# A change to a kernel

A Trainium2 kernel in raw Bass. Each change is traced through the code before it is run; then its result is given, and at the end why.

## The inputs

From the reference program:

~~~python
D_MODEL = 1024
BATCH = 1
SEQ = 256
DEPTH = 1
CHUNK = 64
Q_BLOCK = 128
SB_HEADS = 8
SB_HEAD_DIM = 64
SB_WIDTH = SB_HEADS * SB_HEAD_DIM
RW_HEADS = 8
RW_HEAD_DIM = 64
RW_WIDTH = RW_HEADS * RW_HEAD_DIM
W_LORA = 64
A_LORA = 64
G_LORA = 128
GN_EPS = RW_HEAD_DIM * 1e-5
N_BRANCH = 2
SB_COLS = 3 * SB_WIDTH
RW_COLS = 3 * RW_WIDTH + W_LORA + A_LORA + G_LORA
GATE_COLS = N_BRANCH * D_MODEL
IN_COLS = SB_COLS + RW_COLS + GATE_COLS
D_FF = ((8 * D_MODEL + 3 * 256 - 1) // (3 * 256)) * 256
RMS_EPS = 1e-6
MEM_LEN = 256
ATT_WIDTH = D_MODEL // 2
HEAD_DIM = 64
N_ATT_HEADS = ATT_WIDTH // HEAD_DIM
CONV_WIDTH = D_MODEL - ATT_WIDTH
CONV_K = 3
DILATED_PATTERNS = ((128, 1), (512, 4), (2048, 16))
N_MEM_HEADS = 4
MEM_HEAD_DIM = D_MODEL // N_MEM_HEADS
D_FF_2 = 4 * D_MODEL
NORM_EPS = 1e-6
NEG_INF = -1e30
IN_COLS_2 = 3 * ATT_WIDTH + 3 * CONV_WIDTH
_drawn_inputs = setup_inputs
def setup_inputs(seed=0):
    out = dict(first_inputs(seed))
    for name, value in second_inputs(seed + 1).items():
        if name != "x":
            out[name + "_2"] = value
    return out
def setup_inputs(seed=0):
    import zlib
    import numpy as np
    out = dict(_drawn_inputs(seed))
    spreads = {}
    factors = {'lnx_b': 4.558,
     'g_mix_2': 6.088,
     'g_attn_out_2': 8.0,
     'g_conv_out_2': 8.0,
     'g_xattn_2': 8.0,
     'g_mem_2': 8.0,
     'g_mlp_2': 7.439,
     'g_final_2': 2.725}
    for name, (base, spread) in spreads.items():
        noise = np.random.default_rng([zlib.crc32(name.encode()), seed]).standard_normal(out[name].shape)
        drawn = base * np.exp(spread * noise) if base else spread * noise
        out[name] = __import__('jax').numpy.asarray(drawn.astype(out[name].dtype))
    for name, factor in factors.items():
        out[name] = (out[name] * factor).astype(out[name].dtype)
    return out
~~~

## The kernel

This version passes the check below. Parts that the changes do not touch are left out, as marked.

~~~python
import concourse.bass as bass
from concourse import mybir
from contextlib import ExitStack
import numpy as np
P = 128
SEQ = 256
NT = SEQ // P
D = 1024
KD = D // P
HW = 512
NPAIR = HW // P
HD = 64
NH = HW // HD
# ... lines 14 to 70 left out
def block_kernel(nc, A, out, dbg=None):
# ... lines 72 to 79 left out
    with ctx:
# ... lines 81 to 83 left out
        def sem(name):
            if name not in sems:
                sems[name] = ctx.enter_context(nc.semaphore(name))
            return sems[name]
# ... lines 88 to 94 left out
        XR = 85
# ... lines 96 to 104 left out
        rw = at("rw", W + 24, [P, 14, SEQ])
        eP = at("eP", W + 38, [P, NPAIR, SEQ])
        eN = at("eN", W + 42, [P, NPAIR, SEQ])
        eX = at("eX", W + 46, [P, NPAIR, SEQ])
        kk = at("kk", W + 50, [P, NPAIR, SEQ])
# ... lines 110 to 125 left out
        XT = at("XT", W + 54, [P, 2, NH, HD])
        Tm = at("Tm", W + 58, [P, 2, NH, HD])
        TT = at("TT", W + 62, [P, 2, NH, HD])
        Gm = at("Gm", W + 66, [P, 2, NH, HD])
        at_ = at("a_tok", W + 94, [P, NT, HW])
        AK = at("AK", XR, [P, 2, NH, HD])
        vt_ = at("v_tok", W + 46, [P, NT, HW])
        WT = at("WT", W + 54, [P, 2, NT, NPAIR, HD])
        AV = at("AV", W + 66, [P, 2, NH, HD])
        U0 = at("U0", W + 58, [P, 2, NH, HD])
        kt_ = at("k_tok", XR, [P, NT, HW])
        RK = at("RK", W + 66, [P, 2, NH, HD])
        bt_ = at("b_tok", W + 94, [P, NT, HW])
# ... lines 139 to 207 left out
        PS = ctx.enter_context(nc.psum_tensor("PS", [P, 8 * 512], f32))
        def bank(b):
            return PS[:, b * 512:(b + 1) * 512]
        def C(name):
            a, b = CCOL[name]
            return cst[:, a:b]
        def M(name):
            a, b = CCOL[name]
            return msk[:, a:b]
# ... lines 217 to 227 left out
        def halves(ap, v, second):
            m = 2 ** v
            return ap.rearrange("p (a b) -> p a b", b=2 * m)[:, :, second * m:(second + 1) * m]
# ... lines 231 to 280 left out
        EARLY = {0: UNIT // 4, 1: UNIT // 2}
# ... lines 282 to 340 left out
        def _(pe):
            def mm(o, l, r, start, stop, **kw):
                return nc.tensor.matmul(o, l, r, start=start, stop=stop, **kw)
# ... lines 344 to 350 left out
            def by_feature(u, hi, lo, b, st=None, between=None, later=0, amidst=None):
# ... lines 352 to 370 left out
                if u in EARLY:
                    for k in range(kt):
                        if k * n % EARLY[u] == 0:
                            part = k * n // EARLY[u] + 1
                            if between and part > 1:
                                between(part)
                            if part * EARLY[u] < UNIT:
                                pe.wait_ge(sem(f"part_split{u}"), part)
# ... lines 379 to 402 left out
            def by_token(u, hi, lo, k0, b, first, end, later=0, between=None):
# ... lines 404 to 411 left out
                for k, t, c in steps:
                    ts = slice(t * P, (t + 1) * P)
                    o = bank(b[t * nc_ + c] if isinstance(b, tuple) else b + t * nc_ + c)
# ... lines 415 to 431 left out
            def turn_in(st, src, t, f, place):
                b, c = place(f)
                o = b * 512 + c * SEQ + t * P
                last = nc.tensor.transpose(PS[:, o:o + P], src[:, t, f * P:(f + 1) * P], C("ident"))
# ... lines 436 to 471 left out
            def scale_row(st, b):
                pe.wait_ge(norm_sem(st, "dg"), nth(st, "dg", 1))
                sts = ("mem", "n2") if st == "n2" else (st,)
                for n, s_ in enumerate(sts):
                    for t in range(NT):
                        last = mm(PS[:, b * 512 + n * SEQ + t * P:b * 512 + n * SEQ + (t + 1) * P], one[:], dg[s_][:, t, :], True, True)
# ... lines 478 to 486 left out
            for i, u in enumerate(U_RW):
                if i >= 3:
                    pe.wait_ge(sem("out_evac"), i - 2)
                by_feature(u, xh, xl, RW_BANK[i], None if i else "n1", (lambda part: scale_row("n1", 2)) if i == 1 else None)
                if i == 2:
                    pe.wait_ge(sem("lora_in"), 1)
                    pe.wait_ge(sem("lora_loaded"), 32)
                    for j in range(NPAIR):
                        mm(PS[:, 4 * 512 + j * SEQ:4 * 512 + (j + 1) * SEQ], lora[0:HD, j * P:(j + 1) * P],
                           rw[0:HD, 12, :], True, True)
                    for j in range(NPAIR):
                        last = mm(PS[:, 6 * 512 + j * SEQ:6 * 512 + (j + 1) * SEQ], lora[HD:P, j * P:(j + 1) * P],
                                  rw[HD:P, 12, :], True, True)
                    last.then_inc(sem("lora_out"), 1)
                if i == 4:
# ... lines 502 to 504 left out
                    for j in range(NPAIR):
                        last = mm(PS[0:NH, 4 * 512:4 * 512 + SEQ], C("gather")[:, NH * j:NH * (j + 1)], kq[:, j, :], j == 0,
                                  j == NPAIR - 1)
                    last.then_inc(sem("kk_ss"), 1)
            for i, u in enumerate(U_QK):
                pe.wait_ge(sem("out_evac"), i + 6)
                by_feature(u, xh, xl, (i + 7) % 2)
                if i == 0:
                    pe.wait_ge(sem("kk_rs"), 1)
                    for j in range(NPAIR):
                        last = mm(PS[:, 4 * 512 + j * SEQ:4 * 512 + (j + 1) * SEQ], C("spread")[0:NH, j * P:(j + 1) * P], krs[:],
                                  True, True)
                    last.then_inc(sem("kk_spread"), 1)
            for i, u in enumerate(U_V):
                by_token(u, xh, xl, 4 * i, 2, i == 0, i == 1)
                if i == 0:
                    pe.wait_ge(sem("kk_unit"), 1)
                    pe.wait_ge(sem("gup_loaded"), 16)
                    for j in range(NPAIR):
                        mm(PS[:, 4 * 512 + j * SEQ:4 * 512 + (j + 1) * SEQ], gup[:, j * P:(j + 1) * P], rw[:, 13, :], True, True)
                    pe.wait_ge(sem("rkk"), 1)
                    for j in range(NPAIR):
                        last = mm(PS[:, 6 * 512 + j * SEQ:6 * 512 + (j + 1) * SEQ], C("blockones"), rkk[:, j, :], True, True)
                    last.then_inc(sem("bonus_mm"), 1)
            def half(n):
                return slice(HD * n, HD * n + HD)
            def head(h):
                return slice(HD * h, HD * h + HD)
            def tokens(src, j0, done, crossed=False):
                for tt in range(NT):
                    for j in range(NPAIR):
                        if crossed and tt == 1:
                            for c in range(2):
                                last = mm(PS[half(1 - c), (2 + tt) * 512 + j * P:(2 + tt) * 512 + (j + 1) * P],
                                          src[:, j0 + j, P + c * CHUNK:P + (c + 1) * CHUNK], C("ident"), True, True)
                            continue
                        last = nc.tensor.transpose(PS[:, (2 + tt) * 512 + j * P:(2 + tt) * 512 + (j + 1) * P],
                                                   src[:, j0 + j, tt * P:(tt + 1) * P], C("ident"))
                last.then_inc(sem(done), 1)
            def pairs(l, r, done, b=2, crossed=False):
                for tt in range(NT):
                    for j in range(NPAIR):
                        for c in range(2):
                            ts = slice(tt * P + c * CHUNK, tt * P + (c + 1) * CHUNK)
                            at0 = ((c if crossed else c ^ tt) * NPAIR + j) * HD
                            to = half(c ^ tt if crossed else c)
                            for e in range(2):
                                last = mm(PS[to, (b + e) * 512 + at0:(b + e) * 512 + at0 + HD], l[half(e), j, ts],
                                          r[half(e), j, ts], True, True)
                last.then_inc(sem(done), 1)
            TURN = ((0, 0), (1, 1), (0, 1), (1, 0))
            def out_of(lhs, rhs):
                for s_ in range(NH):
                    for c, tt in TURN:
                        yield c, tt, s_, half(c ^ tt), 2 + c, lhs(c, tt, s_), rhs(c, tt, s_)
            def back_to(lhs, rhs):
                for s_ in range(NH):
# ... lines 562 to 588 stand in the diff
            def before(i):
# ... lines 590 to 605 stand in the diff
                            j, e = h // 2, h % 2
                            for c in range(2):
                                g = c ^ tt
# ... lines 609 to 653 stand in the diff
            pe.wait_ge(sem("gn_pre"), 1)
            def gate_unit(i):
                before(i)
                pe.wait_ge(sem("out_evac"), i + 10)
                by_feature(U_G[i], xh, xl, (i + 11) % 2, None, lambda f: amid(i))
                behind(i)
            for p_ in range(NPAIR):
                if p_ == 0:
                    pe.wait_ge(sem("out_evac"), 11)
                else:
                    pe.wait_ge(sem("sb_arg_read"), p_)
                for e in range(2):
                    mm(PS[:, (4 + e) * 512:(4 + e) * 512 + SEQ], sk[half(e), p_, 0:P], sq[half(e), p_, :], True, False, skip_group_check=True)
                for e in range(2):
                    last = mm(PS[:, (4 + e) * 512 + SEQ:(4 + e) * 512 + 384], sk[half(e), p_, P:SEQ], sq[half(e), p_, P:SEQ], False, True,
                              skip_group_check=True)
                last.then_inc(sem("sb_z"), 1)
                gate_unit(2 * p_)
                pe.wait_ge(sem("sb_lf"), p_ + 1)
                for e in range(2):
                    mm(PS[:, (4 + e) * 512:(4 + e) * 512 + 384], C("tri"), st2[:, e, :], False, False, skip_group_check=True)
                for e in range(2):
                    last = mm(PS[:, (4 + e) * 512 + P:(4 + e) * 512 + SEQ], C("ones"), st2[:, e, SEQ:384], False, True, skip_group_check=True)
# ... lines 677 to 682 stand in the diff
                for e in range(2):
                    last = mm(PS[half(e), ob + P:ob + SEQ], sv[:, 1, head(2 * p_ + e)], st4[:, e, SEQ:384], False, True, skip_group_check=True)
                last.then_inc(sem("sb_o"), 1)
            def place(g):
                return g // 2, g % 2, (g // 2) ^ (g % 2)
            def state_part(g):
                tt, c, x = place(g)
                pe.wait_ge(sem("state"), g)
                for j in range(NPAIR):
                    for e in range(2):
                        o = e * 512 + j * HD
                        last = mm(PS[half(c), o:o + HD], WT[half(e), x, tt, j, :], St[half(e), g, j, :], True, True)
                last.then_inc(sem("u_mm"), 1)
            def state_values(g):
                tt, c, x = place(g)
                for j in range(NPAIR):
                    for e in range(2):
                        o = (2 + g % 2) * 512 + j * HD
                        mm(PS[half(e), o:o + HD], kt_[half(c), tt, head(2 * j + e)], vt_[half(c), tt, head(2 * j + e)], j == 0, False,
                           skip_group_check=True)
            def state_rest(g):
# ... lines 704 to 707 left out
                for j in range(NPAIR):
                    for e in range(2):
                        o = (2 + g % 2) * 512 + j * HD
                        last = mm(PS[half(e), o:o + HD], bt_[half(c), tt, head(2 * j + e)], u[half(c), x, 4 * e + j, :], False,
                                  j == NPAIR - 1, skip_group_check=True)
                last.then_inc(sem("ds_mm"), 1)
            def y_at(tt, c, e, j):
                o = ((4, 6)[tt] + c) * 512 + j * CHUNK
                return PS[half(e), o:o + CHUNK]
            def y_values(tt):
                for c in range(2):
                    for j in range(NPAIR):
                        for e in range(2):
                            last = mm(y_at(tt, c, e, j), vt_[half(c), tt, head(2 * j + e)], RK[half(c), c ^ tt, 4 * e + j, :],
                                      j == 0, False, skip_group_check=True)
                last.then_inc(sem("y_values"), 1)
            def y_state(g):
                tt, c, x = place(g)
                pe.wait_ge(sem("y_values"), tt + 1)
                for j in range(NPAIR):
                    for e in range(2):
                        last = mm(y_at(tt, c, e, j), St[half(e), g, j, :], eP[half(e), j, g * CHUNK:(g + 1) * CHUNK], False, False,
                                  skip_group_check=True)
                last.then_inc(sem("y_states"), 1)
            def y_rest(g):
# ... lines 733 to 736 left out
                for j in range(NPAIR):
                    for e in range(2):
                        last = mm(y_at(tt, c, e, j), u[half(c), x, 4 * e + j, :], RB[half(c), x, 4 * e + j, :], False,
                                  j == NPAIR - 1, skip_group_check=True)
                last.then_inc(sem("y_mm"), 1)
            def y_sum(tt):
                pe.wait_ge(sem("y_evac"), tt + 1)
                for j in range(NPAIR):
                    last = mm(PS[:, (5 - tt) * 512 + j * P:(5 - tt) * 512 + (j + 1) * P], C("blockones"), yT[:, j, tt * P:(tt + 1) * P], True, True)
                last.then_inc(sem("y_sum"), 1)
            def y_squares(tt):
                pe.wait_ge(sem("y_sq"), tt + 1)
                for j in range(NPAIR):
                    last = mm(PS[0:NH, (5 - tt) * 512:(5 - tt) * 512 + P], C("gather")[:, NH * j:NH * (j + 1)], yq[:, j, :], j == 0, j == NPAIR - 1)
                last.then_inc(sem("y_ss"), 1)
            def y_spread(tt):
                pe.wait_ge(sem("y_rs"), tt + 1)
                for j in range(NPAIR):
# ... lines 755 to 761 stand in the diff
            pe.wait_ge(sem("out_evac"), 19)
            state_part(1)
            pe.wait_ge(sem("pair_ready"), 6)
            y_values(0)
            state_rest(1)
            y_state(1)
            y_rest(0)
            y_rest(1)
            state_part(2)
            state_values(2)
# ... lines 772 to 835 left out
            def turn(h):
# ... lines 837 to 841 left out
                for c in range(3):
                    b = (2 + h % 2) * 512 + c * P
                    last = nc.tensor.transpose(PS[:, b:b + P], dp[h % 2][:, c * P:(c + 1) * P], C("ident"))
                last.then_inc(sem("d_T"), 1)
            def head_out(h):
                pe.wait_ge(sem("d_q"), h + 1)
                hs = slice(h * HD, (h + 1) * HD)
                mm(bank(6)[:, hs], dq[h % 2][:, 0:P], v2[:, 0, hs], True, True)
                mm(bank(7)[:, hs], dq[h % 2][:, P:SEQ], v2[:, 0, hs], True, False)
                mm(bank(7)[:, hs], dq[h % 2][:, SEQ:384], v2[:, 1, hs], False, True).then_inc(sem("d_o"), 1)
# ... lines 852 to 880 left out
            for j in range(NPAIR):
                last = mm(PS[:, 2 * 512:2 * 512 + SEQ], C("ones"), cv[:, 1, j, :], j == 0, j == NPAIR - 1)
# ... lines 883 to 909 left out
            def weights_T(h):
# ... lines 911 to 913 left out
                for mt in range(NT):
                    for t in range(NT):
                        b = (4 + h % 2) * 512 + mt * SEQ + t * P
                        last = nc.tensor.transpose(PS[:, b:b + P], mp[h % 2][:, t, mt * P:(mt + 1) * P], C("ident"))
# ... lines 918 to 970 left out
        def _(pool):
# ... lines 972 to 975 left out
            def wide(name):
                return M(name).unsqueeze(1).broadcast_to([P, 2 * NH, HD])
            pool.wait_ge(sem("pair_ready"), 2)
            nc.gpsimd.tensor_tensor(flat(TT), flat(TT), wide("eye"), ALU.add).then_inc(sem("tt_ready"), 1)
            pool.wait_ge(sem("pair_ready"), 3)
            nc.gpsimd.tensor_tensor(flat(Tm), flat(Tm), wide("eye"), ALU.add).then_inc(sem("t_ready"), 1)
        @block.scalar
        def _(act):
            chain = [0]
            def A_(o, i, f, **kw):
                return nc.scalar.activation(o, i, f, **kw)
# ... lines 987 to 990 left out
            def hi(u, n=0, step=0):
# ... lines 992 to 996 left out
                A_(whi[u % RING][:], raw[u % RING][:], ACT.Copy).then_inc(sem("hi_done"), 1)
# ... lines 998 to 1031 left out
            def row_out(st, dst, b, n=SEQ):
                act.wait_ge(norm_sem(st, "row"), nth(st, "row", 1))
                A_(dst, PS[:, b * 512:b * 512 + n], ACT.Copy).then_inc(norm_sem(st, "rs"), 1)
            def round_T(st, g, dst, f0, fs, place, last_of):
                for f in fs:
                    act.wait_ge(norm_sem(st, "T"), nth(st, "T", last_of(f) + 1))
                    b, c = place(f)
                    A_(dst[:, f0 + f, :], PS[:, b * 512 + c * SEQ:b * 512 + (c + 1) * SEQ], ACT.Copy, scale=par_col(g, f)) \
# ... lines 1040 to 1045 left out
            def hi_part(u, q):
                w = EARLY[u]
                whole = (q + 1) * w == UNIT
                A_(whi[u][:, q * w:(q + 1) * w], raw[u][:, q * w:(q + 1) * w], ACT.Copy) \
# ... lines 1050 to 1065 left out
            for i, u in enumerate(U_RW):
                if i != 1:
                    after(u)
                else:
                    act.wait_ge(sem("mixed"), 1)
                    A_(rw[0:HD, 12, :], rw[0:HD, 12, :], ACT.Tanh)
                    A_(rw[:, 13, :], rw[:, 13, :], ACT.Sigmoid).then_inc(sem("lora_in"), 1)
# ... lines 1073 to 1087 left out
            A_(eP[:], cs[:], ACT.Exp, scale=-c0)
            A_(eN[:], cs[:], ACT.Exp, scale=c0)
            A_(eX[:], sg[:], ACT.Exp, scale=-c0).then_inc(sem("decays"), 1)
            for u in U_QK:
                hi(u + RING)
            hi(U_V[0] + RING)
            after(U_V[1])
            act.wait_ge(norm_sem("n1", "dg"), nth("n1", "dg", 1))
            for t in range(NT):
                A_(sv[:, t, :], bank(2 + t), ACT.Copy, scale=col(NORM["n1"] + 4 + t)).then_inc(sem("sv_ready"), 1)
            def bank_pair(dst, given, n_, done):
                act.wait_ge(sem(given), n_)
                flat = dst[:].rearrange("p a n -> p (a n)") if len(dst.shape) == 3 else (
                    dst[:].rearrange("p x s t -> p (x s t)") if len(dst.shape) == 4 else dst[:].rearrange("p c a j t -> p (c a j t)"))
# ... lines 1102 to 1107 stand in the diff
                    last = A_(gates[:, f, :], gates[:, f, :], ACT.Sigmoid, bias=par_col("b_gate", f))
                last.then_inc(sem("gates_ready"), 1)
            for p_ in range(NPAIR):
                act.wait_ge(sem("sb_z"), p_ + 1)
                if p_:
                    act.wait_ge(sem("sb_lf"), p_)
                link(A_(st1[:], PS[:, 4 * 512:6 * 512].rearrange("p (e n) -> p e n", e=2)[:, :, 0:384], ACT.Abs))
# ... lines 1115 to 1142 stand in the diff
                A_(sboh[:, 2 * j:2 * j + 2, :], bank(6 + j).rearrange("p (f t) -> p f t", f=2), ACT.Copy).then_inc(sem("sbo_hi"), 1)
            def y_square(tt):
                act.wait_ge(sem("yc_ready"), tt + 1)
                A_(yq[:], yc[:, :, tt * P:(tt + 1) * P], ACT.Square).then_inc(sem("y_sq"), 1)
            def y_root(tt):
                act.wait_ge(sem("y_ss"), tt + 1)
                A_(grs[:, tt * P:(tt + 1) * P], PS[0:NH, (5 - tt) * 512:(5 - tt) * 512 + P], ACT.Sqrt, scale=1.0 / HD,
                   bias=small[0:NH, GEPS:GEPS + 1]).then_inc(sem("y_sd"), 1)
            def y_round(tt):
                act.wait_ge(sem("y_done"), tt + 1)
                A_(rwoh[:, :, tt * P:(tt + 1) * P], yc[:, :, tt * P:(tt + 1) * P], ACT.Copy).then_inc(sem("rwo_hi"), 1)
            def y_out(tt):
                for c in range(2):
                    g = 2 * tt + c
                    act.wait_ge(sem("y_mm"), g + 1)
                    last = A_(yT[:, :, g * CHUNK:(g + 1) * CHUNK],
                              bank((4, 6)[tt] + c)[:, 0:NPAIR * HD].rearrange("p (j t) -> p j t", j=NPAIR), ACT.Copy)
# ... lines 1160 to 1173 left out
            for i, u in enumerate(U_RO):
                act.wait_ge(sem("merge_sum"), i + 1)
                A_(mh[:, 4 * i:4 * i + 4, :], gates[:, 4 * i:4 * i + 4, :], ACT.Copy).then_inc(sem("merged_hi"), 1)
# ... lines 1177 to 1185 left out
            def post(st, base, u, b):
                deviation_halves(st, lambda t, c: bank(b + 2 * t + c), lambda t, c: part_ready(base, u, t, c))
            def pre(st, g, place, last_of, filler=0):
# ... lines 1189 to 1194 left out
                if filler:
                    act.wait_ge(sem("units_used"), U_KM[filler - 1] + 1)
                    A_(km[:, 2 * filler - 2:2 * filler, :], bank(3).rearrange("p (f t) -> p f t", f=2), ACT.Copy) \
# ... lines 1198 to 1203 left out
            def ffn(i, n=0):
# ... lines 1205 to 1213 left out
                A_(fh[i % 2][:].rearrange("p f t -> p (f t)"), fb[i % 2][:], ACT.Copy).then_inc(sem("ff_hi"), 1)
# ... lines 1215 to 1233 left out
            for t in range(NT):
                A_(v2[:, t, :], bank(2 + t), ACT.Copy, scale=col(NORM["n3"] + 4 + t)).then_inc(sem("v2_ready"), 1)
            for i in range(NH + 1):
# ... lines 1237 to 1246 left out
                if 1 <= i <= NH:
# ... lines 1248 to 1251 left out
                    A_(dq[h % 2][:], PS[:, (2 + h % 2) * 512:(2 + h % 2) * 512 + 384], ACT.Copy).then_inc(sem("d_q"), 1)
# ... lines 1253 to 1262 left out
            def values_evac(t):
                for c in range(2):
                    part_ready(PART_VM, U_VM[3], t, c)
                    A_(vm[:, t, c * 512:(c + 1) * 512], bank(VM_BANKS[2 * t + c]), ACT.Copy, scale=col(NORM["mem"] + 4 + t)) \
                        .then_inc(sem("vm_ready"), 1)
            values_evac(0)
            for j in range(NPAIR):
                act.wait_ge(sem("conv_n"), j + 1)
                A_(m2h[:, 4 + j, :], cv[:, 0, j, :], ACT.Copy).then_inc(sem("conv_hi"), 1)
# ... lines 1272 to 1288 left out
            def weights_evac(h):
# ... lines 1290 to 1292 left out
                A_(mq[h % 2][:].rearrange("p m t -> p (m t)"), bank(4 + h % 2), ACT.Copy).then_inc(sem("m_q"), 1)
            def outputs_hi(h):
                act.wait_ge(sem("m_o"), h + 1)
                A_(omh[:, 2 * h:2 * h + 2, :], bank(6 + h % 2).rearrange("p (e t) -> p e t", e=2), ACT.Copy) \
# ... lines 1297 to 1339 left out
        def _(dve):
# ... lines 1341 to 1352 left out
            def diagonal(st):
                c = NORM[st]
                for t in range(NT):
                    dve.wait_ge(norm_sem(st, "sd"), nth(st, "sd", t + 1))
                    link(V.reciprocal(col(c + 4 + t), col(c + 2 + t)))
                    V.tensor_scalar(dg[st][:, t, :], C("ident"), col(c + 4 + t), None, ALU.mult).then_inc(norm_sem(st, "dg"), 1)
            def inverse(st):
# ... lines 1360 to 1362 left out
                for t in range(NT):
                    last = V.tensor_scalar(dg[st][:, t, :], C("ident"), col(c + 4 + t), None, ALU.mult)
                last.then_inc(norm_sem(st, "dg"), 1)
            def spread(row):
                return row.unsqueeze(1).broadcast_to([P, 2, SEQ])
            def two(b):
                return bank(b).rearrange("p (f t) -> p f t", f=2)
# ... lines 1370 to 1399 left out
            for i, u in enumerate(U_RW):
# ... lines 1401 to 1407 left out
                for f in range(2):
                    r = RW_TILE[i] + f
                    last = V.scalar_tensor_tensor(out=rw[:, r, :], in0=diff[:, f, :], scalar=par_col("mu_rw", r),
                                                  in1=s[:, f, 1:SEQ + 1], op0=ALU.mult, op1=ALU.add)
                last.then_inc(sem("mixed"), 1)
                lo(u + RING)
                if i == 2:
                    dve.wait_ge(sem("mixed"), 3)
                    for j in range(NPAIR):
                        last = V.tensor_scalar(kk[:, j, :], rw[:, 4 + j, :], par_col("k_k", j), None, ALU.mult)
                    link(last)
                    V.tensor_tensor(kq[:], kk[:], kk[:], ALU.mult).then_inc(sem("kk_sq"), 1)
                if i == 4:
                    dve.wait_ge(sem("lora_evac"), 1)
                    dve.wait_ge(sem("msk_loaded"), 16)
                    for j in range(NPAIR):
                        last = V.tensor_tensor_scan(cs[:, j, :], M("reset"), sg[:, j, :], 0.0, ALU.mult, ALU.add)
                    link(last)
                    V.tensor_tensor(sg[:], cs[:], sg[:], ALU.subtract).then_inc(sem("cs"), 1)
                if i == 5:
                    for j in range(NPAIR):
                        link(V.tensor_scalar(eP[:, j, :], ag[:, j, :], 1.0, par_col("k_a", j), ALU.subtract, ALU.mult))
                        last = V.scalar_tensor_tensor(out=rw[:, 4 + j, :], in0=eP[:, j, :], scalar=1.0, in1=rw[:, 4 + j, :],
                                                      op0=ALU.add, op1=ALU.mult)
# ... lines 1432 to 1436 left out
                if i == 6:
                    dve.wait_ge(sem("k_mod"), 1)
                    for j in range(NPAIR):
                        last = V.scalar_tensor_tensor(out=rkk[:, j, :], in0=rw[:, j, :], scalar=par_col("r_k", j),
                                                      in1=rw[:, 4 + j, :], op0=ALU.mult, op1=ALU.mult)
# ... lines 1442 to 1451 left out
            V.tensor_tensor(kk[:].rearrange("p j t -> p (j t)"), kk[:].rearrange("p j t -> p (j t)"), PS[:, 4 * 512:6 * 512],
# ... lines 1453 to 1456 left out
            V.tensor_copy(dec[:], eP[:].rearrange("p j (g c) -> p j g c", c=CHUNK)[:, :, :, CHUNK - 1])
            link(V.scalar_tensor_tensor(out=eX[:].rearrange("p j t -> p (j t)"), in0=kk[:].rearrange("p j t -> p (j t)"), scalar=-1.0,
                                        in1=eX[:].rearrange("p j t -> p (j t)"), op0=ALU.mult, op1=ALU.mult))
            link(V.tensor_tensor(kk[:], kk[:], ag[:], ALU.mult))
            queries(2)
            link(V.tensor_tensor(kk[:], kk[:], eN[:], ALU.mult))
            dve.wait_ge(sem("mixed"), 7)
            V.tensor_tensor(eN[:], rw[:, 4:8, :], eN[:], ALU.mult)
            V.tensor_tensor(eP[:], rw[:, 0:4, :], eP[:], ALU.mult).then_inc(sem("rw_pre"), 1)
# ... lines 1466 to 1468 left out
            dve.wait_ge(sem("rw_pre"), 1)
            for j in range(NPAIR):
                V.tensor_scalar(rw[:, j, :], PS[:, 4 * 512 + j * SEQ:4 * 512 + (j + 1) * SEQ], par_col("lnx_w", j), None, ALU.mult)
            for j in range(2):
                last = V.tensor_tensor(bon[:, 2 * j:2 * j + 2, :], bank(6 + j).rearrange("p (j t) -> p j t", j=2),
                                       rw[:, 8 + 2 * j:10 + 2 * j, :], ALU.mult)
            link(last)
            for j in range(NPAIR):
                last = V.scalar_tensor_tensor(out=rw[:, 4 + j, :], in0=bon[:, j, :], scalar=par_col("lnx_b", j),
                                              in1=PS[:, 4 * 512 + j * SEQ:4 * 512 + (j + 1) * SEQ], op0=ALU.add, op1=ALU.mult)
            last.then_inc(sem("gn_pre"), 1)
            lo(U_V[1] + RING)
            def pair_out(dst, mask, n_, b=2):
                dve.wait_ge(sem("pair_mm"), n_)
                m = M(mask).unsqueeze(1).unsqueeze(1).broadcast_to([P, 2, NPAIR, HD])
                for e in range(2):
                    last = V.tensor_tensor(dst[:, :, NPAIR * e:NPAIR * (e + 1), :],
# ... lines 1486 to 1516 stand in the diff
                    pair_out(Tm, "level1", 3)
                elif i < 6:
                    joined(i)
            for p_ in range(NPAIR):
# ... lines 1521 to 1528 stand in the diff
                link(V.scalar_tensor_tensor(out=st2[:], in0=z, scalar=0.0, in1=st1[:], op0=ALU.max, op1=ALU.add))
                V.tensor_tensor(st2[:], st2[:], M("sb_neg").unsqueeze(1).broadcast_to([P, 2, 384]), ALU.mult).then_inc(sem("sb_lf"), 1)
                if p_ == 0:
                    pair_out(TT, "above1", 2, 6)
                gate_unit(2 * p_)
                dve.wait_ge(sem("sb_arg"), p_ + 1)
                if p_:
                    dve.wait_ge(sem("sb_w"), p_)
                V.scalar_tensor_tensor(out=st3[:], in0=z, scalar=0.0, in1=C("sb_add").unsqueeze(1).broadcast_to([P, 2, 384]),
                                       op0=ALU.min, op1=ALU.add).then_inc(sem("sb_arg_read"), 1)
# ... lines 1539 to 1541 left out
            def decay(g):
                return dec[:, :, g].unsqueeze(2).broadcast_to([P, NPAIR, HD])
            def state(g):
                dve.wait_ge(sem("ds_mm"), g + 1)
                new = bank(2 + g % 2)[:, 0:NPAIR * HD].rearrange("p (j t) -> p j t", j=NPAIR)
                if g:
                    link(V.tensor_tensor(dS[:], new, St[:, g], ALU.add))
                V.tensor_tensor(St[:, g + 1], dS[:] if g else new, decay(g), ALU.mult).then_inc(sem("state"), 1)
            def tokens_u(g):
# ... lines 1551 to 1553 left out
                dve.wait_ge(sem("chunk_ready"), 3)
                V.tensor_tensor(Uc[r, x].rearrange("p (e j) t -> p e (j t)", e=2),
                                PS[r, 0:1024].rearrange("p (e n) -> p e n", e=2)[:, :, 0:NPAIR * HD],
                                U0[r, x].rearrange("p (e j) t -> p e (j t)", e=2), ALU.add).then_inc(sem("u_ready"), 1)
            def y_center(tt):
                dve.wait_ge(sem("y_sum"), tt + 1)
                t = slice(tt * P, (tt + 1) * P)
                V.scalar_tensor_tensor(out=yc[:, :, t], in0=bank(5 - tt).rearrange("p (j t) -> p j t", j=NPAIR), scalar=-1.0 / HD,
                                       in1=yT[:, :, t], op0=ALU.mult, op1=ALU.add).then_inc(sem("yc_ready"), 1)
# ... lines 1563 to 1566 left out
            def y_scale(tt):
                dve.wait_ge(sem("y_spread"), tt + 1)
                t = slice(tt * P, (tt + 1) * P)
                link(V.tensor_tensor(yc[:, :, t], yc[:, :, t], bank(5 - tt).rearrange("p (j t) -> p j t", j=NPAIR), ALU.mult))
                link(V.tensor_tensor(yc[:, :, t], yc[:, :, t], rw[:, 0:4, t], ALU.mult))
                V.tensor_tensor(yc[:, :, t], yc[:, :, t], rw[:, 4:8, t], ALU.add).then_inc(sem("y_done"), 1)
# ... lines 1573 to 1576 left out
            pair_out(RB, "incl", 6, 4)
            state(0)
            tokens_u(1)
            for j in range(2):
                dve.wait_ge(sem("sbo_hi"), j + 1)
                V.tensor_tensor(sbol[:, 2 * j:2 * j + 2, :], bank(6 + j).rearrange("p (f t) -> p f t", f=2),
# ... lines 1583 to 1596 left out
            def gate(i, u, base):
                dve.wait_ge(sem("units_used"), u + 1)
                for c in range(2):
                    g = gates[:, base + 4 * i + 2 * c:base + 4 * i + 2 * c + 2, :].rearrange("p f t -> p (f t)")
                    last = V.tensor_tensor(g, bank(2 * i + c), g, ALU.mult)
# ... lines 1602 to 1607 left out
            for i, u in enumerate(U_RO):
                link(gate(i, u, 8))
                V.tensor_tensor(gates[:, 4 * i:4 * i + 4, :], gates[:, 4 * i:4 * i + 4, :], gates[:, 8 + 4 * i:12 + 4 * i, :], ALU.add) \
# ... lines 1611 to 1625 left out
            def post(st, gain, loaded, b, then):
# ... lines 1627 to 1629 left out
                for t in range(NT):
                    for c in range(2):
                        h = slice(512 * c, 512 * c + 512)
                        dve.wait_ge(norm_sem(st, "sq"), nth(st, "sq", 2 * t + c + 1))
                        V.tensor_tensor(tmp[:, t, h], bank(b + 2 * t + c), gain[:, h], ALU.mult).then_inc(norm_sem(st, "y"), 1)
# ... lines 1635 to 1637 left out
                    for c in range(2):
                        h = slice(512 * c, 512 * c + 512)
                        V.scalar_tensor_tensor(out=xres[:, t, h], in0=tmp[:, t, h], scalar=col(n + 4 + t), in1=xres[:, t, h],
                                               op0=ALU.mult, op1=ALU.add).then_inc(norm_sem(then, "x"), 1)
            def residual(base, u, b, then):
                for t in range(NT):
                    for c in range(2):
                        h = slice(512 * c, 512 * c + 512)
                        part_ready(base, u, t, c)
                        V.tensor_tensor(xres[:, t, h], xres[:, t, h], bank(b + 2 * t + c), ALU.add).then_inc(norm_sem(then, "x"), 1)
# ... lines 1648 to 1704 left out
            for i in range(NH):
                if i < NH:
# ... lines 1707 to 1711 left out
                    V.scalar_tensor_tensor(out=z[:], in0=PS[:, b:b + 384], scalar=HD ** -0.5, in1=C("dil"), op0=ALU.mult, op1=ALU.add) \
# ... lines 1713 to 1738 left out
            for t in range(NT):
                V.tensor_tensor(att[:, t, :].rearrange("p (h e) -> p h e", h=NH), bank(6 + t).rearrange("p (h e) -> p h e", h=NH),
                                col(DRL + NH * t, NH).unsqueeze(2).broadcast_to([P, NH, HD]), ALU.mult).then_inc(sem("att_raw"), 1)
# ... lines 1742 to 1862 left out
~~~

## The check

Each version is built for the chip and then run in the instruction-level simulator with its race detector on. The run must end, and the outputs must be finite and agree with the reference within bounds. A version can fail by a data race, a semaphore race, a deadlock, NaN or inf, wrong values, a read of memory that it has not written, or a refusal by the build. The simulator fills memory that was never written with NaN and refuses most reads of bytes that still belong to an earlier tile. The race detector takes semaphore waits and drains, with what follows from them, as order. Queue order serves between TensorE's matmuls and transposes, except in the row-tile case below; on another engine it does not order a compute instruction's write after an earlier compute instruction's read, whatever the distance. It also counts as data races, when nothing orders them, two engines on one PSUM bank and 32-partition quadrant, reads included; two matmuls from different row tiles of one tiling mode into one bank and quadrant; and two Pool instructions in which different Q7 cores both read or both write the same 16 partitions, the cores being counted from each operand's start partition. A wait on an engine's compute instruction covers its earlier compute instructions. Most reads of SBUF or PSUM bytes last written under another tensor's name are refused, padding included.

## Change 1, to the kernel above

~~~diff
--- before.py
+++ after.py
@@ -562,27 +562,31 @@
                     for c, tt in TURN:
                         yield c, tt, s_, half(c), 2 + (c ^ tt), lhs(c, tt, s_), rhs(c, tt, s_)
             def lower(v):
+                n = HD // 2
                 pe.wait_ge(sem("t_ready"), v)
-                pe.wait_ge(sem("tt_ready"), v)
-                for c, tt, s_, h, b, l, r in out_of(lambda c, tt, s_: XT[half(c), c ^ tt, s_, :], lambda c, tt, s_: Tm[half(c), c ^ tt, s_, :]):
-                    last = mm(PS[h, b * 512 + s_ * HD:b * 512 + (s_ + 1) * HD], l, r, True, True)
+                if v == 1:
+                    pe.wait_ge(sem("tt_ready"), 1)
+                else:
+                    turned(v - 1)
+                if v == 6:
+                    return
+                for c, tt, s_, h, b, l, r in out_of(lambda c, tt, s_: XT[half(c), c ^ tt, s_, :],
+                                                    lambda c, tt, s_: halves(Tm[half(c), c ^ tt, s_, :], v, 0)):
+                    last = mm(PS[h, b * 512 + s_ * n:b * 512 + (s_ + 1) * n], l, r, True, True)
                 last.then_inc(sem("g_mm"), 1)
+            def turned(v):
+                n = HD // 2
+                for c, tt, s_, h, b, l, r in out_of(lambda c, tt, s_: Tm[half(c), c ^ tt, s_, :],
+                                                    lambda c, tt, s_: halves(C("ident")[half(c), half(c)], v, 1)):
+                    last = mm(PS[h, b * 512 + 256 + s_ * n:b * 512 + 256 + (s_ + 1) * n], l, r, True, True)
+                last.then_inc(sem("turn_mm"), 1)
             def join(v):
                 pe.wait_ge(sem("g_ready"), v)
+                pe.wait_ge(sem("tt_ready"), v)
                 n = HD // 2
-                if v < 5:
-                    for c, tt, s_, h, b, l, r in back_to(lambda c, tt, s_: TT[half(c ^ tt), c, s_, :],
-                                                         lambda c, tt, s_: halves(Gm[half(c ^ tt), c, s_, :], v, 0)):
-                        last = mm(PS[h, b * 512 + s_ * n:b * 512 + (s_ + 1) * n], l, r, True, True)
-                    last.then_inc(sem("joins"), 1)
-                for tt in range(NT):
-                    if tt == 1 and v < 5:
-                        pe.wait_ge(sem("joins"), v)
-                    for s_ in range(NH):
-                        for c in range(2):
-                            g = half(c ^ tt)
-                            o = (2 + c) * 512 + 256 + s_ * n
-                            last = mm(PS[g, o:o + n], Gm[g, c, s_, :], halves(TT[g, c, s_, :], v, 1), True, True)
+                for c, tt, s_, h, b, l, r in back_to(lambda c, tt, s_: TT[half(c ^ tt), c, s_, :],
+                                                     lambda c, tt, s_: halves(Gm[half(c ^ tt), c, s_, :], v, 0)):
+                    last = mm(PS[h, b * 512 + s_ * n:b * 512 + (s_ + 1) * n], l, r, True, True)
                 last.then_inc(sem("join_mm"), 1)
             def slot_head(s_):
                 return 2 * (s_ % NPAIR) + s_ // NPAIR
@@ -590,16 +594,50 @@
                 if i == 1:
                     pe.wait_ge(sem("pair_ready"), 3)
                     tokens(eX, 0, "tok_T", True)
-                if i == 2:
-                    pe.wait_ge(sem("t_ready"), 2)
-                    pe.wait_ge(sem("tt_ready"), 2)
-                    pairs(eN, eX, "pair_mm")
-                if i == 3:
-                    pe.wait_ge(sem("t_ready"), 3)
-                    pe.wait_ge(sem("tt_ready"), 3)
-                    pe.wait_ge(sem("pair_ready"), 4)
-                    tokens(rw, 8, "tok_T")
+                    pairs(eN, eX, "pair_mm", 6)
                 if i == 6:
+                    pe.wait_ge(sem("t_ready"), 6)
+                    for c, tt, s_, h, b, l, r in out_of(lambda c, tt, s_: AK[half(c), c ^ tt, s_, :],
+                                                        lambda c, tt, s_: vt_[half(c), tt, head(slot_head(s_))]):
+                        last = mm(PS[h, b * 512 + s_ * HD:b * 512 + (s_ + 1) * HD], l, r, True, True)
+                    last.then_inc(sem("chunk_mm"), 1)
+                if i == 7:
+                    pe.wait_ge(sem("chunk_ready"), 2)
+                    for c, tt, s_, h, b, l, r in back_to(lambda c, tt, s_: TT[half(c ^ tt), c, s_, :], lambda c, tt, s_: AV[half(c ^ tt), c, s_, :]):
+                        last = mm(PS[h, b * 512 + s_ * HD:b * 512 + (s_ + 1) * HD], l, r, True, True)
+                    last.then_inc(sem("chunk_mm"), 1)
+            def amid(i):
+                if i == 0:
+                    pe.wait_ge(sem("sv_ready"), 2)
+                    pe.wait_ge(sem("rw_pre"), 1)
+                    pairs(kk, eX, "pair_mm")
+                    pairs(kk, eX, "pair_mm", 6, True)
+                elif i < 6:
+                    if i == 1:
+                        pe.wait_ge(sem("tok_ready"), 1)
+                    lower(i)
+                elif i == 6:
+                    pe.wait_ge(sem("chunk_ready"), 1)
+                    lower(6)
+                else:
+                    pe.wait_ge(sem("chunk_ready"), 3)
+                    tokens(eN, 0, "tok_T")
+                    pe.wait_ge(sem("sb_arg_read"), NPAIR)
+                    pairs(eN, eP, "pair_mm", 4)
+            def behind(i):
+                if i == 0:
+                    pe.wait_ge(sem("pair_ready"), 1)
+                    pairs(eX, kk, "pair_mm")
+                elif i < 6:
+                    join(i)
+                    if i in (2, 3):
+                        pe.wait_ge(sem("pair_ready"), 4)
+                        pe.wait_ge(sem("tok_ready"), i - 1)
+                        for j in range(NPAIR):
+                            last = nc.tensor.transpose(PS[:, 7 * 512 + j * P:7 * 512 + (j + 1) * P],
+                                                       rw[:, 8 + j, (i - 2) * P:(i - 1) * P], C("ident"))
+                        last.then_inc(sem("tok_T"), 1)
+                elif i == 6:
                     pe.wait_ge(sem("tt_ready"), 6)
                     for tt in range(NT):
                         for h in range(NH):
@@ -609,45 +647,8 @@
                                 o = (2 + g) * 512 + (tt * NPAIR + j) * HD
                                 last = mm(PS[half(e), o:o + HD], at_[half(g), tt, head(h)], TT[half(g), c, slot(h), :], True, True)
                     last.then_inc(sem("chunk_mm"), 1)
-                if i == 7:
-                    pe.wait_ge(sem("chunk_ready"), 3)
-                    tokens(eN, 0, "tok_T")
-            def amid(i):
-                if i == 0:
-                    pe.wait_ge(sem("sv_ready"), 2)
-                    pe.wait_ge(sem("rw_pre"), 1)
-                    pairs(kk, eX, "pair_mm")
-                    pairs(kk, eX, "pair_mm", 6, True)
-                elif i < 6:
-                    if i == 1:
-                        pe.wait_ge(sem("tok_ready"), 1)
-                    if i == 2:
-                        pe.wait_ge(sem("pair_ready"), 4)
-                    if i == 3:
-                        pe.wait_ge(sem("tok_ready"), 2)
-                    lower(i)
-                elif i == 6:
-                    pe.wait_ge(sem("chunk_ready"), 1)
-                    for c, tt, s_, h, b, l, r in out_of(lambda c, tt, s_: AK[half(c), c ^ tt, s_, :],
-                                                        lambda c, tt, s_: vt_[half(c), tt, head(slot_head(s_))]):
-                        last = mm(PS[h, b * 512 + s_ * HD:b * 512 + (s_ + 1) * HD], l, r, True, True)
-                    last.then_inc(sem("chunk_mm"), 1)
                 else:
-                    pe.wait_ge(sem("sb_arg_read"), NPAIR)
-                    pairs(eN, eP, "pair_mm", 4)
-            def behind(i):
-                if i == 0:
-                    pe.wait_ge(sem("pair_ready"), 1)
-                    pairs(eX, kk, "pair_mm")
-                elif i < 6:
-                    join(i)
-                elif i == 6:
-                    pe.wait_ge(sem("chunk_ready"), 2)
-                    for c, tt, s_, h, b, l, r in back_to(lambda c, tt, s_: TT[half(c ^ tt), c, s_, :], lambda c, tt, s_: AV[half(c ^ tt), c, s_, :]):
-                        last = mm(PS[h, b * 512 + s_ * HD:b * 512 + (s_ + 1) * HD], l, r, True, True)
-                    last.then_inc(sem("chunk_mm"), 1)
-                else:
-                    pe.wait_ge(sem("tok_ready"), 3)
+                    pe.wait_ge(sem("tok_ready"), 4)
                     tokens(kk, 0, "tok_T")
                     pe.wait_ge(sem("pair_ready"), 5)
                     pairs(kk, eP, "pair_mm", 4)
@@ -677,6 +678,10 @@
                 last.then_inc(sem("sb_arg"), 1)
                 gate_unit(2 * p_ + 1)
                 pe.wait_ge(sem("sb_w"), p_ + 1)
+                if p_ == 0:
+                    pe.wait_ge(sem("pair_ready"), 4)
+                if p_ == 2:
+                    pe.wait_ge(sem("tok_ready"), 3)
                 ob = (6 + p_ // 2) * 512 + p_ % 2 * SEQ
                 for e in range(2):
                     mm(PS[half(e), ob:ob + SEQ], sv[:, 0, head(2 * p_ + e)], st4[:, e, 0:SEQ], True, False, skip_group_check=True)
@@ -755,7 +760,7 @@
                     last = mm(PS[:, (5 - tt) * 512 + j * P:(5 - tt) * 512 + (j + 1) * P], C("spread")[0:NH, j * P:(j + 1) * P],
                               grs[:, tt * P:(tt + 1) * P], True, True)
                 last.then_inc(sem("y_spread"), 1)
-            pe.wait_ge(sem("tok_ready"), 4)
+            pe.wait_ge(sem("tok_ready"), 5)
             state_values(0)
             state_rest(0)
             state_values(1)
@@ -1102,6 +1107,9 @@
                 for n in range(2):
                     last = A_(flat[:, 512 * n:512 * n + 512], bank(2 + n), ACT.Copy)
                 last.then_inc(sem(done), 1)
+            def values_tile(tt):
+                act.wait_ge(sem("tok_T"), 2 + tt)
+                A_(vt_[:, tt, :], bank(7), ACT.Copy).then_inc(sem("tok_ready"), 1)
             def gate_sigmoid(c):
                 act.wait_ge(sem("out_evac"), 13 + 2 * c)
                 for f in range(4 * c, 4 * c + 4):
@@ -1115,28 +1123,29 @@
                 link(A_(st1[:], st1[:], ACT.Exp, scale=-1.0))
                 A_(st1[:], st1[:], ACT.Ln, bias=1.0).then_inc(sem("sb_ln"), 1)
                 if p_ == 3:
-                    bank_pair(WT, "chunk_mm", 1, "chunk_ready")
+                    bank_pair(AV, "chunk_mm", 1, "chunk_ready")
                 if p_:
                     hi(U_G[2 * p_ - 1] + RING)
                 if p_ == 3:
-                    bank_pair(AV, "chunk_mm", 2, "chunk_ready")
+                    bank_pair(WT, "chunk_mm", 2, "chunk_ready")
                     bank_pair(U0, "chunk_mm", 3, "chunk_ready")
                 if p_ == 0:
                     bank_pair(at_, "tok_T", 1, "tok_ready")
                 if p_ == 1:
-                    bank_pair(vt_, "tok_T", 2, "tok_ready")
-                if p_ == 3:
-                    bank_pair(kt_, "tok_T", 3, "tok_ready")
+                    values_tile(0)
                 act.wait_ge(sem("sb_arg_read"), p_ + 1)
                 if p_:
                     act.wait_ge(sem("sb_o"), p_)
                 A_(st4[:], st3[:], ACT.Exp).then_inc(sem("sb_w"), 1)
                 hi(U_G[2 * p_] + RING)
+                if p_ == 1:
+                    values_tile(1)
                 if p_ == 3:
+                    bank_pair(kt_, "tok_T", 4, "tok_ready")
                     nc.scalar.preload_act_table_set("sigmoid_and_others")
                     gate_sigmoid(0)
                     gate_sigmoid(1)
-                    bank_pair(bt_, "tok_T", 4, "tok_ready")
+                    bank_pair(bt_, "tok_T", 5, "tok_ready")
             gate_sigmoid(2)
             act.wait_ge(sem("sb_o"), NPAIR)
             for j in range(2):
@@ -1486,31 +1495,37 @@
                                            bank(b + e).rearrange("p (x j t) -> p x j t", x=2, j=NPAIR), m, ALU.mult)
                 last.then_inc(sem("pair_ready"), 1)
             def lower_out(v):
-                dve.wait_ge(sem("g_mm"), v)
-                m = M(f"level{2 ** v}").unsqueeze(1).broadcast_to([P, NH, HD])
+                n = 2 ** v
+                if v < 6:
+                    dve.wait_ge(sem("g_mm"), v)
+                if v > 1:
+                    dve.wait_ge(sem("turn_mm"), v - 1)
+                    for x in range(2):
+                        last = V.tensor_copy(halves(TT[:, x].rearrange("p s t -> p (s t)"), v - 1, 1),
+                                             bank(2 + x)[:, 256:512].rearrange("p (a b) -> p a b", b=2 ** (v - 1)))
+                    last.then_inc(sem("tt_ready"), 1)
+                if v == 6:
+                    return
+                m = M(f"level{n}").rearrange("p (a b) -> p a b", b=2 * n)[:, :, 0:n].unsqueeze(1).broadcast_to([P, NH, HD // (2 * n), n])
                 for x in range(2):
-                    last = V.tensor_tensor(Gm[:, x], bank(2 + x).rearrange("p (s t) -> p s t", s=NH), m, ALU.mult)
+                    last = V.tensor_tensor(Gm[:, x].rearrange("p s (a b) -> p s a b", b=2 * n)[:, :, :, 0:n],
+                                           bank(2 + x)[:, 0:256].rearrange("p (s a b) -> p s a b", s=NH, b=n), m, ALU.mult)
                 last.then_inc(sem("g_ready"), 1)
             def joined(v):
-                def add(tile, x, second):
-                    part = halves(tile[:, x].rearrange("p s t -> p (s t)"), v, second)
-                    new = bank(2 + x)[:, 256 * second:256 * second + 256].rearrange("p (a b) -> p a b", b=2 ** v)
-                    return V.tensor_tensor(part, part, new, ALU.add)
                 dve.wait_ge(sem("join_mm"), v)
-                if v < 5:
-                    for x in range(2):
-                        last = add(Tm, x, 0)
-                    last.then_inc(sem("t_ready"), 1)
                 for x in range(2):
-                    last = add(TT, x, 1)
-                last.then_inc(sem("tt_ready"), 1)
+                    part = halves(Tm[:, x].rearrange("p s t -> p (s t)"), v, 0)
+                    last = V.tensor_tensor(part, part, bank(2 + x)[:, 0:256].rearrange("p (a b) -> p a b", b=2 ** v), ALU.add)
+                last.then_inc(sem("t_ready"), 1)
             def gate_unit(i):
                 if i:
                     lo(U_G[i - 1] + RING)
-                if 0 < i < 6:
+                if 0 < i < 7:
                     lower_out(i)
                 elif i == 7:
                     pair_out(RK, "incl", 5, 4)
+                if i == 1:
+                    pair_out(AK, "strict", 4, 6)
                 dve.wait_ge(sem("units_used"), U_G[i] + 1)
                 V.tensor_tensor(gates[:, 2 * i:2 * i + 2, :], two((i + 11) % 2), spread(rs1[:]), ALU.mult).then_inc(sem("out_evac"), 1)
                 if i == 0:
@@ -1521,8 +1536,6 @@
                 z = PS[:, 4 * 512:6 * 512].rearrange("p (e n) -> p e n", e=2)[:, :, 0:384]
                 if p_ == 0:
                     pair_out(XT, "strict", 1)
-                if p_ == 1:
-                    pair_out(AK, "strict", 4)
                 dve.wait_ge(sem("sb_ln"), p_ + 1)
                 if p_:
                     dve.wait_ge(sem("sb_arg"), p_)
~~~

### Trace

1. Hunks in order.
 - PE `lower`/`turned`/`join`: banks 2 and 3, half-width columns; `turned` writes columns 256..511; semaphore `turn_mm` is new, `joins` is gone.
 - PE `before`: AK pairs move to unit 1, banks 6/7; AV product at 6; U0 product at 7.
 - PE `amid`/`behind`: `lower(6)` at 6, tokens(eN) in amid 7, value transposes to bank 7 after units 2 and 3, WT product behind 6.
 - PE pair loop: waits `pair_ready` 4 at p_=0 and `tok_ready` 3 at p_=2. Final wait becomes `tok_ready` 5.
 - ACT: `values_tile`; AV, WT, U0 order; kt_ on count 4, bt_ on count 5.
 - DVE: `lower_out` copies TT and writes only first halves of Gm; `joined` updates Tm only; AK evacuation moves to unit 1.

2. Is the algebra kept? Old TT update: `Gm.T @ halves(TT, v, 1)`, the transpose of Tm's update. Now `turned(v-1)` computes `Tm.T @ ident[:, second halves]`, that is, the second-half columns of Tm transposed. `joined(v-1)` adds only to first-half columns of Tm, and the masked G has rows in second halves, so in TT only second-half columns change. First-half columns of TT stay valid. Tm is at `[half(c), c ^ tt]`; the output goes to half(c^tt), bank 2+c, and DVE copies bank 2+x to `TT[:, x]`, so it lands in `TT[half(c^tt), c]`, which `back_to` callers read. Closed.

3. Shapes. v=1: m=2, 16 groups of 2 per slot, 32 columns, 8 slots: 256. PSUM `(s a b)` with b=2 gives a=16; mask gives HD//4=16. v=3: a=4, b=8. v=5: a=1, b=32. TT copy at `lower_out(6)`: b=32, 8 groups; TT flat 512/64=8 groups. Each operand has at most three free dims, the form a 3-D `tensor_tensor` takes; only one input is PSUM. Turn columns: 256+7*32+32=512, within the bank.

4. Are unwritten Gm columns read? `join` reads only `halves(Gm[...], v, 0)`, and `lower_out(v)` wrote exactly those at the same v. The old full-width use of Gm as stationary operand is removed. v=5 reads 0..31, written with n=32. Closed by the 0:n slice.

5. Counts on t_ready and tt_ready. Pool gives 1 each. `joined(1..5)` brings t_ready to 6; `lower_out(2..6)` brings tt_ready to 6. PE trip v=1: waits 1 and 1, g_mm 1; DVE Gm, g_ready 1; join, join_mm 1; Tm, t_ready 2. Trip v=3: PE waits t_ready 3, turned(2) gives turn_mm 2, lower gives g_mm 3; DVE waits both, tt_ready 3, g_ready 3; join(3) waits both. v=6: only turned(5), turn_mm 5, tt_ready 6. Pool's increments precede DVE's through PE's waits and g_mm, so no wait can be met by either of two unordered increments.

6. Banks 2/3 and SBUF hazards. turned(v-1) starts after t_ready v, whose increment follows DVE's bank reads. DVE reads only after g_mm v (or turn_mm 5), when PE has finished. join writes after g_ready v and tt_ready v, so both DVE reads are over. TT overwrite follows join_mm v-1; Tm overwrite follows g_mm v, which covers turned's reads of Tm; Gm overwrite follows join_mm v-1. Row tiles: `out_of` reads half(c) into bank 2+c, and `back_to` reads half(c^tt) into bank 2+(c^tt). One row tile per bank. All these groups are single start/stop products, so has_written clearing by start (the Trainium skill, PSUM page: the whole bank on the quadrant) loses no sum.

7. Banks 6/7 and AK. pair_mm order: amid 0 gives 1 and 2, behind 0 gives 3, before(1) gives 4. DVE order: XT 1, TT 2, Tm 3, AK 4. before(1) waits pair_ready 3, past the TT read of 6/7. AK's read meets no PE access there until sb_o at p_=0, which now waits pair_ready 4. `pairs` uses row tile e on bank b+e. Could that wait deadlock? DVE reaches AK after g_mm 1 from amid(1), issued earlier on PE. Closed. AK sits at XR and is now written about one unit earlier; the other occupants of XR are in left-out lines, so only the printed alias kt_ can be judged.

8. Value tiles. behind(2): pair_ready 4, tok_ready 1, bank 7, tok_T 2. ACT p_=1 `values_tile(0)` waits 2, gives tok_ready 2. behind(3) waits tok_ready 2, tok_T 3; `values_tile(1)` gives 3. Does ACT block PE? values_tile(0) comes after sb_ln 2; PE behind(2) needs g_ready 2 and tt_ready 2, which need DVE past sb_ln 2. tok_T 3 is issued before PE waits sb_w 2, and ACT gives sb_w 2 before values_tile(1). Bank 7's first sb_o is p_=2, which waits tok_ready 3; p_=0,1 use bank 6. vt_ overlays eX: its last PE reads are in before(1), ahead of tok_T 2. Transpose layout `j * P` matches `vt_[:, tt, :]`. Closed.

9. Unit 6. before(6) waits t_ready 6: join(5)'s PSUM is read. AK and vt_ are complete (pair_ready 4, tok_ready 3 waited at p_=0,2). chunk_mm 1; ACT writes AV over Gm, after join(5) finished reading since the semaphore covers PE's earlier instructions. amid(6) waits chunk_ready 1, then turned(5) reads Tm, still intact because U0 (the same bytes) is written only after chunk_mm 3. WT overlays XT, last read by lower(5). behind(6) waits tt_ready 6, giving chunk_mm 2.

10. Unit 7. before(7) waits chunk_ready 2, U0 product, chunk_mm 3. Does ACT waiting chunk_mm 3 before sb_arg_read 4 lock? PE needs sb_lf 4 first, issued by DVE before gate_unit(6); sb_arg 4 needs no ACT step after that. before(7) precedes any sb_w 4 wait. Then amid(7) waits chunk_ready 3, tok_T 4. ACT gives sb_w 4 before kt_, needing no later PE step. behind(7) waits tok_ready 4 for banks 2/3 free; tok_T 5; bt_ gives 5; PE's `tok_ready` 5 precedes state_values(0). RK over AV waits pair_mm 5, after U0's read. kt_ over AK follows before(6). bt_ over at_ follows behind(6).

11. Same-engine order on ACT and DVE. AV, WT and U0 are separate bytes; each reused tile passes through a PE semaphore both ways, so no DVE write relies on queue order against an older read. The hi/lo weight calls keep their order; values_tile(1) and kt_ wait only on units whose weights were rounded earlier, subject to RING in left-out lines.

12. Weighing: no fault found. The riskiest new access is DVE's copy of PSUM columns 256..511 into TT while Tm and banks 2/3 turn over; `dve.wait_ge(sem("turn_mm"), v - 1)` together with `pe.wait_ge(sem("tt_ready"), v)` in `join` closes it. The residual risk is the earlier write of AK at XR. The forecast is a pass.

Verdict before the run: it passes the check (chance of passing: 86 in 100).

### Result

The version passed the check. It also gave the right result on a Trainium2 chip.

## Why change 1 passed

A near version failed with a data race:

~~~text
PsumBankConflict: PSUM bank conflict (core 0): PE WRITE(PS) and the earlier DVE READ(PS) both use PSUM bank 6, partitions 0-31, and nothing orders them: the earlier instruction is DVE instruction #122 and engine PE is only synchronized with DVE instructions through #121.
Prior Instruction I-7223 : DVE TensorTensor wait:S[pair_mm]>=4 out=[dt.float32@AK_96_set:[[1024, 128], [512, 2], [1, 256]]] in=[dt.float32@PS_set+3072:[[4096, 128], [1, 512]], dt.float16@msk_59_set+64:[[1280, 128], [0, 2], [0, 4], [1, 64]]] op=AluOpType.mult 
[cut]
~~~

From that version to this one:

~~~diff
--- before.py
+++ after.py
@@ -679,4 +679,8 @@
                 gate_unit(2 * p_ + 1)
                 pe.wait_ge(sem("sb_w"), p_ + 1)
+                if p_ == 0:
+                    pe.wait_ge(sem("pair_ready"), 4)
+                if p_ == 2:
+                    pe.wait_ge(sem("tok_ready"), 3)
                 ob = (6 + p_ // 2) * 512 + p_ % 2 * SEQ
                 for e in range(2):
@@ -1493,4 +1497,6 @@
             def lower_out(v):
                 n = 2 ** v
+                if v < 6:
+                    dve.wait_ge(sem("g_mm"), v)
                 if v > 1:
                     dve.wait_ge(sem("turn_mm"), v - 1)
@@ -1501,5 +1507,4 @@
                 if v == 6:
                     return
-                dve.wait_ge(sem("g_mm"), v)
                 m = M(f"level{n}").rearrange("p (a b) -> p a b", b=2 * n)[:, :, 0:n].unsqueeze(1).broadcast_to([P, NH, HD // (2 * n), n])
                 for x in range(2):
~~~

The easiest place to break was the reuse of banks 6 and 7. Unit 1 now puts the AK product there (`pairs(eN, eX, "pair_mm", 6)`), and DVE reads it with `pair_out(AK, "strict", 4, 6)` just after `lower_out(1)`. The first `sb_o` product then writes bank 6. Its other waits reach DVE only up to `g_ready` 1 (through `join(1)`), and `sb_w` 1 descends from an earlier `sb_arg_read`. `pe.wait_ge(sem("pair_ready"), 4)` at `p_ == 0` covers both AK reads.

The near version lacks that wait. Its message names DVE #122, the AK read at `PS_set+3072` (6 * 512, bank 6), with PE synchronized only through #121, the last instruction before it. The PE write is not printed in full; it is likely the `sb_o` matmul.

The near version also waited `g_mm` only after the TT copy. PE's `lower(v)` products could then write banks 2 and 3 during DVE's read. The message shown does not report that; the early `g_mm` wait closes it. At `p_ == 2`, `tok_ready` 3 states that PE stays off bank 7 until ACT has copied the value tiles; `sb_w` 3, which ACT gives after `values_tile(1)` and PE has just waited for, already orders this.

The rule is in the check and the PSUM page: two engines on one bank and quadrant need an order, reads included.

The trace in hindsight. The forecast was right. Step 7 decided it: it named the AK read in banks 6/7, the `sb_o` write and the `pair_ready` 4 wait between them. Step 6 closed the banks 2/3 overlap through `g_mm`, and step 8 closed bank 7.

Step 10 has one false clause: "sb_arg 4 needs no ACT step after that". `gate_unit(6)` stands before `sb_arg` 4, and its `amid(6)` waits `chunk_ready` 1, which ACT's AV copy gives after `sb_ln` 4. There is still no cycle, since that copy needs only `chunk_mm` 1 from `before(6)`.

Step 12 also credits too little: the `turn_mm` wait and the `tt_ready` wait in `join` do not by themselves close the TT copy. The near version had both, and `lower(v)` could still write banks 2 and 3 during the copy; the `g_mm` wait ahead of the copy, which step 6 names, is also needed.

Steps 7 and 11 left open other users of XR and the `RING` timing, in left-out lines. The pass shows no fault there under the check.

To carry over. When a product moves to PSUM banks that a later TensorE group reuses, find the last other-engine read of each bank and check that a wait before the next TensorE write covers that exact read, not the one just before it. Do the same where one bank holds two products and only the first is waited for.
